# A change to a kernel

A Trainium2 kernel in raw Bass. Each change is traced through the code before it is run; then its result is given, and at the end why.

## The inputs

From the reference program:

~~~python
D_MODEL = 1024
BATCH = 1
SEQ = 128
DEPTH = 2
DEC_BATCH = 1
DEC_SEQ = 512
PAST_LEN = 128
GRID_W = 64
D_MIX = 1024
EPS = 1e-6
MLA_HEADS = 4
Q_LORA = 256
KV_LORA = 128
QK_NOPE = 64
QK_ROPE = 32
V_HEAD = 64
MLA_OUT = MLA_HEADS * V_HEAD
ROPE_THETA = 10000.0
ROPE_FREQS = QK_ROPE // 4
MLA_SCALE = (QK_NOPE + QK_ROPE) ** -0.5
ATTN_BLOCK = 128
SSD_HEADS = 8
SSD_HEADDIM = 64
SSD_INNER = SSD_HEADS * SSD_HEADDIM
SSD_GROUPS = 2
SSD_DSTATE = 64
SSD_CONV = 5
SSD_CHUNK = 128
SSD_CONV_DIM = SSD_INNER + 2 * SSD_GROUPS * SSD_DSTATE
CM_CH = 256
CM_KERNEL = 31
PEER_HEADS = 8
PEER_NKEYS = 128
PEER_EXPERTS = PEER_NKEYS * PEER_NKEYS
PEER_QDIM = 256
PEER_TOPK = 16
PEER_BLOCK = 128
IN_DIM = Q_LORA + KV_LORA + QK_ROPE + SSD_INNER + SSD_CONV_DIM + 2 * SSD_HEADS + 2 * CM_CH
kernel_name = 'hybrid_mla_ssd_conformer_peer_diffusion_step'
~~~

The reference program's inputs, by name, type and shape:

~~~text
x_prompt: float32 [1, 128, 1024]
x_sample: float32 [1, 512, 1024]
cache_ckv: float32 [1, 2, 128, 128]
cache_kpe: float32 [1, 2, 128, 32]
state_ssm: float32 [1, 2, 2, 8, 64, 64]
c: float32 [1, 1024]
c_ctx: float32 [1024]
norm1_g: float32 [2, 1024]
norm2_g: float32 [2, 1024]
w_ada: float32 [2, 1024, 6144]
b_ada: float32 [2, 6144]
w_in: float32 [2, 1024, 2224]
q_norm_g: float32 [2, 256]
w_uq: float32 [2, 256, 384]
kv_norm_g: float32 [2, 128]
w_ukv: float32 [2, 128, 512]
ssd_conv_w: float32 [2, 5, 768]
ssd_conv_b: float32 [2, 768]
ssd_dt_bias: float32 [2, 2, 8]
ssd_a_log: float32 [2, 2, 8]
ssd_d: float32 [2, 8]
ssd_norm_g: float32 [2, 512]
cm_dw_w: float32 [2, 31, 256]
cm_dw_b: float32 [2, 256]
cm_ln_g: float32 [2, 256]
cm_ln_b: float32 [2, 256]
w_out: float32 [2, 1024, 1024]
peer_wq: float32 [2, 1024, 2048]
peer_keys: float32 [2, 2, 128, 128]
peer_u: float32 [2, 16384, 1024]
peer_v: float32 [2, 16384, 1024]
final_g: float32 [1024]
~~~

## The kernel

This version passes the check below. Parts that the changes do not touch are left out, as marked.

~~~python
import itertools
from contextlib import ExitStack
import numpy as np
import concourse.bass as bass
from concourse import mybir
ALU = mybir.AluOpType
ACT = mybir.ActivationFunctionType
AX = mybir.AxisListType
F32 = mybir.dt.float32
U32 = mybir.dt.uint32
I32 = mybir.dt.int32
P = 128
D = 1024
DC = D // P
L = 2
GROUP_BLOCKS = (1, 4)
FIRST_BLOCK = (0, 1)
NBLK = 5
KV_BLOCKS = (1, 5)
EPS = 1e-6
Q_LORA, KV_LORA, ROPE = 256, 128, 32
HEADS, NOPE, VH = 4, 64, 64
QK = NOPE + ROPE
MLA_SCALE = float(QK) ** -0.5
SH, SP_, SN, SG = 8, 64, 64, 2
INNER = SH * SP_
SCONV = 5
XBC = INNER + 2 * SG * SN
XCH = XBC // P
CM = 256
CMK = 31
IN_DIM = Q_LORA + KV_LORA + ROPE + INNER + XBC + 2 * SH + 2 * CM
OFF_Z = Q_LORA + KV_LORA + ROPE
OFF_X = OFF_Z + INNER
OFF_DT = OFF_X + XBC
OFF_G = OFF_DT + 2 * SH
TOK = OFF_Z + 2 * SH
PH, NK, TOPK = 8, 128, 16
NEXP = NK * NK
SLOTS = PH * TOPK
RING, SPARE = 5, 4
DIAGS, DOTS = 4, 16
WU = 256
NW = 3
AHEAD = 5
ARENA = 16392
ADA_UNITS = 6 * D // WU
IN_UNITS, OUT_UNITS, PQ_UNITS = 9, D // WU, 2048 // WU
GROUP_UNITS = IN_UNITS + OUT_UNITS + PQ_UNITS
LAYER_UNITS = ADA_UNITS + 2 * GROUP_UNITS
def unit_buffers():
    place, before, turn = [], [], []
    used, times = {}, {}
    for n in range(2 * LAYER_UNITS):
        ring = range(NW + (AHEAD if n < ADA_UNITS else 0))
        j = min(ring, key=lambda x: used.get(x, -1))
        place.append(j)
        before.append(used.get(j, -1))
        turn.append(times.get(j, 0) + 1)
        used[j], times[j] = n, turn[-1]
    return place, before, turn
UNIT_AT, UNIT_BEFORE, UNIT_TURN = unit_buffers()
PAR = {}
# ... lines 64 to 68 left out
NPAR = _at
COLS = PAR["kvg"][0]
ROWS = NPAR - COLS
C_ID, C_UI, C_LI, C_LS, C_US, C_ONE, C_IOTA = range(7)
FULL_COUNTS = {
    "mod": (ADA_UNITS, 0), "modT": (16, 0),
    "n1": (2, 8), "pa": (2, 8), "pz": (2, 8), "px": (6, 6), "pg": (4, 4),
    "xt": (5, 5), "ct": (1, 4), "cT": (1, 4),
    "cs": (1, 4), "cb": (1, 4), "dd": (4, 16), "y": (2, 8), "yo": (2, 8), "st": (2, 8), "yT": (1, 4),
    "at": (1, 4), "kn": (4, 8), "v": (1, 5), "q": (1, 4), "qT": (1, 4),
    "sc": (4, 32), "pT": (4, 32), "o": (4, 16), "aT": (1, 4),
    "wo": (4, 16), "n2": (2, 8), "pq": (16, 16), "ps": (4, 16), "ht": (2, 8),
}
def ssd_steps(g):
    nb = GROUP_BLOCKS[g]
    return [(i % 2, i // 2 if i % 2 == 0 else nb - 1 - i // 2) for i in range(2 * nb)]
def attn_steps(g):
    return [(b, h) for b in range(GROUP_BLOCKS[g]) for h in range(HEADS)]
def key_segments(g):
    return [(0, P)] if g == 0 else [(0, P), (P, 512)]
def mod_steps():
    out, turned, waiting = [], 0, None
    for u in range(ADA_UNITS):
        out.append(("mod", u, u))
        if waiting is not None:
            out.append(("modT", turned, waiting))
            turned, waiting = turned + 1, None
        if (u // 4) not in (2, 5):
            waiting = u
    return out
def points(*runs):
    return {(stage, i): rows for stage, instances, rows in runs for i in instances}
BESIDE_SAMPLE = points(("n1", [7], 2), ("pa", range(4), 2), ("pa", range(4, 8), 1), ("px", range(6), 1),
                       ("pg", range(4), 1), ("conv", [5], 4), ("taps", range(4, 30, 5), 2), ("cT", [3], 4), ("st", range(8), 3), ("yT", [3], 3), ("v", [4], 3),
                       ("head", range(0, 24, 2), 2), ("head", range(1, 24, 2), 1), ("wo", range(16), 1), ("n2", [7], 3), ("pq", range(8), 2))
BESIDE_PROMPT = points(("mod", range(24), 2), ("n1", [1], 3), ("pa", range(2), 2), ("pz", range(2), 2), ("px", range(6), 1),
# ... lines 105 to 107 left out
HALF = PH // 2
CHOICE = 14
SECOND_AT, GATES_AT = 30, 122
def slot_buffers():
    place, before, turn = [], [], []
    used, times = {}, {}
    for n in range(L * NBLK):
        b = n % NBLK - 1
        alone = b >= 0 and (b < 3 or n // NBLK == L - 1)
        ring = range(RING + (min(b + 2, SPARE) if alone else 0))
        for k in range(SLOTS):
            j = min(ring, key=lambda x: used.get(x, -1))
            place.append(j)
            before.append(used.get(j, -1))
            turn.append(times.get(j, 0) + 1)
            used[j], times[j] = n * SLOTS + k, turn[-1]
    return place, before, turn
SLOT_AT, SLOT_BEFORE, SLOT_TURN = slot_buffers()
class Beside:
    LAST = SLOTS + 2
    def __init__(self, run):
        self.run, self.n, self.m, self.points, self.choice = run, None, self.LAST + 1, {}, {}
    def start(self, n, at_points, choice=None):
        self.n, self.m, self.points, self.choice = n, 0 if choice is None else -CHOICE, at_points, choice
    def advance(self):
        if self.m >= 0:
            self.run(self.n, self.m)
        elif self.m + CHOICE in self.choice:
            self.choice[self.m + CHOICE]()
        self.m += 1
    def point(self, stage, i):
        for _ in range(self.points.get((stage, i), 0)):
            if self.m <= self.LAST:
                self.advance()
    def rest(self):
        while self.m <= self.LAST:
            self.advance()
def in_tiles(g):
    nb = GROUP_BLOCKS[g]
    return ([("pa", i) for i in range(2 * nb)]
            + [("px", 0), ("px", 1), ("px", 2), ("xt", 0), ("px", 3), ("xt", 1), ("px", 4), ("xt", 2), ("px", 5), ("xt", 3),
               ("pg", 0), ("xt", 4), ("pg", 1), ("pg", 2), ("pg", 3)])
def with_taps(g, ahead):
    n = 2 * GROUP_BLOCKS[g]
    out = [("pz", i) for i in range(min(ahead, n))]
    for k in range(CMK):
        if k % 3 == 2 and ahead + k // 3 < n:
            out.append(("pz", ahead + k // 3))
        out.append(("taps", k))
    return out
def in_unit(s, i, nb):
    return {"pa": i // nb, "px": 2 + i // 2, "pg": 5 + i // 2, "pz": 7 + i // nb}[s]
POINTS_AT = {("xt", 0): [("px", 0)], ("xt", 1): [("px", 1)], ("xt", 2): [("px", 2)], ("xt", 3): [("px", 3)], ("xt", 4): [("px", 4)],
             ("pg", 1): [("px", 5), ("pg", 0)], ("pg", 2): [("pg", 1)], ("pg", 3): [("pg", 2), ("pg", 3), ("conv", 5)]}
def psum_order():
    out = []
    for l in range(L):
        out += [(s, l, 0, i) for s, i, _ in mod_steps()]
        for g in range(2):
# ... lines 167 to 186 left out
                        out += [("pT", l, g, (b * HEADS + h - 1) * seg + s) for s in range(seg)]
                    if h >= 2:
                        out.append(("o", l, g, b * HEADS + h - 2))
                out.append(("aT", l, g, b))
            out += [("wo", l, g, i) for i in range(OUT_UNITS * nb)]
            out += [("n2", l, g, i) for i in range(2 * nb)]
            out += [("pq", l, g, i) for i in range(8)] + [(s, l, g, i) for s in ("ht", "ps") for i in range(2)]
            out += [("pq", l, g, i) for i in range(8, 16)] + [("ps", l, g, 2), ("ps", l, g, 3)]
            for b in range(1, nb):
                out += [("ht", l, g, 2 * b), ("ht", l, g, 2 * b + 1)]
                out += [("ps", l, g, 4 * b + i) for i in range(4)]
    return out
def build(nc, x_in, ckvT_c, kpeT_c, h0, condT, w_ada, b_ada, w_in, w_uq, w_ukv, w_out, w_pq, keysT, uv, par, row, consts,
# ... lines 200 to 202 left out
    BANKS = 6
    with ExitStack() as ctx:
        def sb(name, shape, dt=F32):
            return ctx.enter_context(nc.sbuf_tensor(name, shape, dt))
        class Stage:
            def __init__(self, name, n=(1, 1), step=1):
                self.sem = ctx.enter_context(nc.semaphore(name))
                self.n, self.step = n, step
            def at(self, l, g=0, i=0):
                return self.sem, (l * sum(self.n) + (self.n[0] if g else 0) + i + 1) * self.step
        acc = ctx.enter_context(nc.psum_tensor("expert_acc", [P, 2, 512], F32))
        rot = ctx.enter_context(nc.psum_tensor("rotating", [P, BANKS, 512], F32))
        full = {s: Stage(f"{s}_full", n) for s, n in FULL_COUNTS.items()}
        free = {s: Stage(f"{s}_drained", n) for s, n in FULL_COUNTS.items()}
        def tile(s, l, g, i):
            return rot[:, place[(s, l, g, i)] % BANKS, :]
        X = sb("x", [P, NBLK, D])
        hT = sb("hT", [P, DC, 512])
        W = sb("w_ring", [P, NW, DC, WU])
        UV_ring = sb("uv_ring", [P, RING, 2 * D])
        G = sb("gates", [P, 5, D])
        C = sb("const_mats", [P, 7, P])
# ... lines 225 to 234 left out
        ex = sb("decays", [P, 4, 48])
        aneg = sb("a_neg", [P, 16])
        idxs = sb("expert_index", [P, 2, SLOTS], U32)
        gat = sb("expert_gate", [P, 2, SLOTS])
        dots = sb("u_dot", [P, DOTS])
        gel = sb("gelu", [P, DOTS])
        diag = sb("diag", [P, DIAGS, P])
        bn = sb("conv_norm_stats", [P, 4, 8])
        htok_p = sb("prompt_rows", [P, D])
        arena = sb("arena", [P, ARENA])
        used = [0]
        def at(off, *shape, dt=F32):
            n = int(np.prod(shape))
            used[0] = max(used[0], off + n)
            assert off + n <= ARENA, off + n
            a = arena[:, off:off + n]
            if dt is not F32:
                a = a.bitcast(dt)
            if len(shape) > 1:
                names = " ".join(f"d{i}" for i in range(len(shape)))
                a = a.rearrange(f"p ({names}) -> p {names}", **{f"d{i}": s for i, s in enumerate(shape)})
            return a
# ... lines 257 to 259 left out
        def mixer_tiles(g):
            if g == 0:
# ... lines 262 to 271 left out
                QT = [at(12164 + k * 512, HEADS, P) for k in range(2)]
# ... lines 273 to 275 left out
                PT = [at(6276 + k * P, 1, P) for k in range(2)]
# ... lines 277 to 280 left out
            else:
# ... lines 282 to 284 left out
                BC = at(6336, 2, 512)
# ... lines 286 to 301 left out
                KT = at(1728, HEADS, 640)
                V = at(4288, 5, HEADS * VH)
                QT = [at(5568 + k * 512, HEADS, P) for k in range(2)]
# ... lines 305 to 309 left out
                PT = [at(10496 + k * 640, 5, P) for k in range(2)]
# ... lines 311 to 316 left out
        UV = [UV_ring[:, j, :] for j in range(RING)] + [at(2 * D * j, 2 * D) for j in range(SPARE)]
# ... lines 318 to 328 left out
        htok = [at(13584, D), at(ARENA - 512 - D, D)]
        psum_out = at(ARENA - 512, 512)
        w_loaded = [ctx.enter_context(nc.semaphore(f"w_loaded{k}")) for k in range(NW + AHEAD)]
        WB = [W[:, k] for k in range(NW)] + [UV_ring[:, k, :].rearrange("p (c n) -> p c n", c=DC) for k in range(AHEAD)]
# ... lines 333 to 371 left out
        s_pup = Stage("peer_added", (1, 4))
        s_fin = ctx.enter_context(nc.semaphore("final_rows_ready"))
        s_nfs = ctx.enter_context(nc.semaphore("final_scaled"))
        s_fg = Stage("final_g_loaded", step=16)
        s_gat = [ctx.enter_context(nc.semaphore(f"rows_gathered{j}")) for j in range(RING + SPARE)]
        s_dot = ctx.enter_context(nc.semaphore("u_dotted"))
        s_gel = ctx.enter_context(nc.semaphore("gelu_done"))
        s_dg = ctx.enter_context(nc.semaphore("diag_ready"))
        s_vs = ctx.enter_context(nc.semaphore("v_summed"))
        dve_chain = ctx.enter_context(nc.semaphore("dve_chain"))
        act_chain = ctx.enter_context(nc.semaphore("act_chain"))
        pool_chain = ctx.enter_context(nc.semaphore("pool_chain"))
        class Chain:
            def __init__(self, eng, sem):
                self.eng, self.sem, self.n = eng, sem, 0
            def __call__(self, ins):
                self.n += 1
                ins.then_inc(self.sem, 1)
                self.eng.wait_ge(self.sem, self.n)
        def gate_tile(l, which, g):
            return 3 + l % 2 if (which, g) == (1, 1) else 2 * which + g
        def blk(l, g, b):
            return l * NBLK + FIRST_BLOCK[g] + b
        def w_unit(l, g, kind, u):
            n = l * LAYER_UNITS
            if kind == "ada":
                return n + u
            return n + ADA_UNITS + g * GROUP_UNITS + {"in": 0, "out": IN_UNITS, "pq": IN_UNITS + OUT_UNITS}[kind] + u
# ... lines 400 to 419 left out
        def _(sp):
# ... lines 421 to 427 left out
            def load_w(n, src):
                if UNIT_BEFORE[n] >= 0:
                    sp.wait_ge(*unit_left(UNIT_BEFORE[n]))
                for k in range(2):
                    sp.dma_start(WB[UNIT_AT[n]][:, 4 * k:4 * k + 4, :],
                                 src[512 * k:512 * k + 512, :].rearrange("(c p) n -> p c n", p=P)).then_inc(w_loaded[UNIT_AT[n]], 16)
            for l in range(L):
# ... lines 435 to 451 left out
                for g in range(2):
# ... lines 453 to 484 left out
                    for u in range(PQ_UNITS):
                        load_w(w_unit(l, g, "pq", u), w_pq[l, :, u * WU:(u + 1) * WU])
            sp.wait_ge(*s_pup.at(L - 1, 1, 3))
            sp.dma_start(at(2 * D, D), final_g.rearrange("(a n) -> a n", a=1).broadcast_to([P, D])).then_inc(s_fg.sem, 16)
            for n in range(NBLK):
                sp.wait_ge(s_fin, n + 1)
                sp.dma_start(y_out[n * P:(n + 1) * P, :], X[:, n, :]).then_inc(s_out.sem, 16)
            sp.wait_ge(s_out.sem, NBLK * 16)
            sp.wait_ge(*s_mout.at(L - 1))
        @block.gpsimd
        def _(pool):
            for l in range(L):
                for g in range(2):
                    for b in range(GROUP_BLOCKS[g]):
                        n = blk(l, g, b)
                        for k in range(SLOTS):
                            m = n * SLOTS + k
                            j = SLOT_AT[m]
                            if k == 0:
                                pool.wait_ge(*s_idx.at(l, g, 2 * b))
                                if g:
                                    pool.wait_ge(*full["ps"].at(l, 1, min(4 * b + 7, 15)))
                            elif g and k == SLOTS // 2:
                                pool.wait_ge(*s_idx.at(l, g, 2 * b + 1))
                            if SLOT_BEFORE[m] >= 0:
                                pool.wait_ge(s_vs, SLOT_BEFORE[m] + 1)
                            pool.indirect_dma_start(out=UV[j], out_offset=None, in_=uv,
                                                    in_offset=bass.IndirectOffsetOnAxis(ap=idxs[:, n % 2, k:k + 1], axis=0)).then_inc(s_gat[j], 16)
        @block.tensor
        def _(pe):
            fills = iter(order)
            def fill(s, l, g, i):
                assert next(fills) == (s, l, g, i), (s, l, g, i)
                n = place[(s, l, g, i)]
                if n >= BANKS:
                    old = order[n - BANKS]
                    pe.wait_ge(*free[old[0]].at(*old[1:]))
                return rot[:, n % BANKS, :]
            def weights(l, g, kind, u):
                n = w_unit(l, g, kind, u)
                pe.wait_ge(w_loaded[UNIT_AT[n]], 32 * UNIT_TURN[n])
                return WB[UNIT_AT[n]]
            def done(ins, s):
                ins.then_inc(full[s].sem, 1)
            def turn(out, src):
                return pe.transpose(out, src, C[:, C_ID, :])
            def norm_T(s, l, g):
                for b in range(GROUP_BLOCKS[g]):
                    pe.wait_ge(*s_xn[s].at(l, g, b))
                    for half in range(2):
                        t = fill(s, l, g, 2 * b + half)
                        for c in range(4):
                            k = 4 * half + c
                            ins = turn(t[:, c * P:(c + 1) * P], xn[b % 2][:, k * P:(k + 1) * P])
                        done(ins, s)
            def add_v(n, k):
                m = n * SLOTS + k
                if n and k == 0:
                    pe.wait_ge(s_pup.sem, n)
                pe.wait_ge(s_dg, m + 1)
                for half in range(2):
                    ins = pe.matmul(acc[:, half, :], diag[:, m % DIAGS, :], UV[SLOT_AT[m]][:, D + 512 * half:D + 512 * half + 512],
                                    start=(k == 0), stop=(k == SLOTS - 1), skip_group_check=True)
                ins.then_inc(s_vs, 1)
            def add_beside(n, m):
                if 2 <= m <= SLOTS + 1:
                    add_v(n, m - 2)
            beside = Beside(add_beside)
            pe.wait_ge(s_const.sem, 16 * 7)
            for l in range(L):
                pe.wait_ge(*s_cond.at(l))
                for s, i, u in mod_steps():
                    if s == "mod":
                        w = weights(l, 0, "ada", u)
# ... lines 559 to 569 left out
                for g in range(2):
                    (tokA, zs, xtok, BC, Cz, yacc, xbcT, hcv, cacc, tz, th, ctok, ctmp, vtmp, Em, xdt, xdec, gm, Sbd, ytmp, KT, V, QT, ckvT, cqT, kp96, qtok, Pm, PT, attn, rtmp, otmp, junk) = mixer_tiles(g)
                    nb = GROUP_BLOCKS[g]
                    T = nb * P
# ... lines 574 to 730 left out
                            done(ins, "wo")
                            beside.point("wo", u * nb + b)
                    norm_T("n2", l, g)
                    beside.point("n2", 2 * nb - 1)
                    pe.wait_ge(*free["n2"].at(l, g, 2 * nb - 1))
                    def score_block(b, first=0, last=4):
                        for half in range(0 if first else 2):
                            t = fill("ht", l, g, 2 * b + half)
                            for c in range(4):
                                ins = turn(t[:, c * P:(c + 1) * P], hT[:, 4 * half + c, b * P:(b + 1) * P])
                            done(ins, "ht")
                        for k in range(first, last):
                            t = fill("ps", l, g, 4 * b + k)
                            for m in range(4):
                                ins = pe.matmul(t[:, m * P:(m + 1) * P], qT[:, b, 4 * k + m, :],
                                                keys[:, m % 2, :], start=True, stop=True)
                            done(ins, "ps")
                    for u in range(PQ_UNITS):
# ... lines 749 to 756 left out
                        if u == 3:
                            pe.wait_ge(*free["pq"].at(l, g, 7))
                            score_block(0, 0, 2)
                    pe.wait_ge(*free["pq"].at(l, g, 15))
                    score_block(0, 2, 4)
                    beside.rest()
                    if g == 0:
                        beside.start(blk(l, 0, 0), BESIDE_SAMPLE, {})
                        continue
                    for b in range(nb):
                        if b + 1 < nb:
                            score_block(b + 1)
                        n = blk(l, g, b)
                        if b + 1 == nb and l + 1 < L:
# ... lines 771 to 775 left out
        def _(act):
            chain = Chain(act, act_chain)
            def tile_of(s, l, g, i):
                act.wait_ge(*full[s].at(l, g, i))
                return tile(s, l, g, i)
            def norm_rows(s, l, g, rows):
# ... lines 782 to 789 left out
                for b in range(nb):
                    if b >= 2:
                        act.wait_ge(*full[s].at(l, g, 2 * (b - 2) + 1))
                    nc.scalar.activation(xn[b % 2], rows(b), ACT.Copy, scale=st[:, 24 + b:25 + b]).then_inc(s_xn[s].sem, 1)
            def gelu(n, k):
                m = n * SLOTS + k
                act.wait_ge(s_dot, m + 1)
                nc.scalar.activation(gel[:, m % DOTS:m % DOTS + 1], dots[:, m % DOTS:m % DOTS + 1], ACT.Gelu).then_inc(s_gel, 1)
            def gelu_beside(n, m):
                if m < SLOTS:
                    gelu(n, m)
            beside = Beside(gelu_beside)
            act.wait_ge(s_const.sem, 16 * 7)
            act.wait_ge(s_x.sem, 16)
            for l in range(L):
                nc.scalar.activation(sc_c[:, 1], sc_c[:, 0], ACT.Tanh, scale=0.5).then_inc(s_condt.sem, 1)
                chain(nc.scalar.activation(aneg[:], pr[:, l, slice(*PAR["alog"])], ACT.Exp))
                for u in range(ADA_UNITS):
                    beside.point("mod", u)
                for g in range(2):
                    (tokA, zs, xtok, BC, Cz, yacc, xbcT, hcv, cacc, tz, th, ctok, ctmp, vtmp, Em, xdt, xdec, gm, Sbd, ytmp, KT, V, QT, ckvT, cqT, kp96, qtok, Pm, PT, attn, rtmp, otmp, junk) = mixer_tiles(g)
                    nb = GROUP_BLOCKS[g]
                    T = nb * P
                    seg = len(key_segments(g))
                    if g:
                        if l:
                            act.wait_ge(s_pup.sem, blk(l, 0, 0))
                    elif l:
                        act.wait_ge(*s_gate.at(l - 1, 1, 7))
                        act.wait_ge(s_vs, blk(l - 1, 1, 3) * SLOTS)
                    norm_rows("n1", l, g, lambda b: X[:, FIRST_BLOCK[g] + b, :])
                    beside.point("n1", 2 * nb - 1)
                    def silu_tanh(c):
                        act.wait_ge(*s_cconv.at(l, g, c))
                        if c >= 2:
                            act.wait_ge(*s_silu.at(l, g, c - 2))
                        nc.scalar.activation(th[c % 2][:, 0:T], ctmp[c % 2][:, 0:T] if c < 4 else BC[:, c - 4, 0:T],
                                             ACT.Tanh).then_inc(s_ctanh.sem, 1)
# ... lines 828 to 900 left out
                    KO = P if g else 0
                    for b in range(nb):
                        t = tile_of("at", l, g, b)
# ... lines 904 to 909 left out
                        ins.then_inc(free["at"].sem, 1)
                    segs = key_segments(g)
                    for h in range(HEADS):
                        for k, (lo, w_) in enumerate(segs):
                            t = tile_of("kn", l, g, h * seg + k)
                            nc.scalar.activation(KT[0:64, h, lo:lo + w_], t[0:64, 0:w_], ACT.Copy).then_inc(free["kn"].sem, 1)
                    beside.point("v", KV_BLOCKS[g] - 1)
                    for b in range(nb):
                        t = tile_of("q", l, g, b)
                        if b >= 2:
                            act.wait_ge(*full["qT"].at(l, g, b - 2))
                        nc.scalar.activation(qtok[b % 2], t[:, 0:HEADS * QK], ACT.Copy).then_inc(free["q"].sem, 1)
                        t = tile_of("qT", l, g, b)
                        if b >= 2:
                            act.wait_ge(*full["sc"].at(l, g, (b - 1) * HEADS * seg - 1))
                        nc.scalar.activation(QT[b % 2][0:QK].rearrange("p h m -> p (h m)"), t[0:QK, :], ACT.Copy).then_inc(free["qT"].sem, 1)
                        for h in range(HEADS + 2):
                            if h >= HEADS:
# ... lines 928 to 942 left out
                        nc.scalar.activation(hT[:, 0:2, b * P:(b + 1) * P], t[:, 0:256].rearrange("p (j m) -> p j m", j=2),
                                             ACT.Copy).then_inc(free["aT"].sem, 1)
                    for i in range(OUT_UNITS * nb):
                        beside.point("wo", i)
                    act.wait_ge(*free["wo"].at(l, g, OUT_UNITS * nb - 1))
                    act.wait_ge(*s_mout.at(l))
                    norm_rows("n2", l, g, lambda b: X[:, FIRST_BLOCK[g] + b, :])
                    beside.point("n2", 2 * nb - 1)
                    act.wait_ge(*free["n2"].at(l, g, 2 * nb - 1))
                    def drain_scores(b, first=0, last=4):
                        for half in range(0 if first else 2):
                            t = tile_of("ht", l, g, 2 * b + half)
                            if b >= 2 and half == 0:
                                act.wait_ge(s_dot, (blk(l, g, b) - 1) * SLOTS)
                            nc.scalar.activation((htok[b % 2] if g else htok_p[:])[:, 512 * half:512 * half + 512], t, ACT.Copy).then_inc(free["ht"].sem, 1)
                        for k in range(first, last):
                            t = tile_of("ps", l, g, 4 * b + k)
                            if b and k == 0:
                                act.wait_ge(*s_idx.at(l, g, 2 * b - 1))
                            nc.scalar.activation(scs[:, 4 * k:4 * k + 4, :].rearrange("p s n -> p (s n)"), t, ACT.Copy).then_inc(free["ps"].sem, 1)
                    def gate_exp(i, heads=slice(0, PH), l=l, g=g):
                        act.wait_ge(*s_bsub.at(l, g, i))
                        nc.scalar.activation(bv[:, heads], bv[:, heads], ACT.Exp).then_inc(s_bexp.sem, 1)
                    for i in range(16):
                        t = tile_of("pq", l, g, i)
                        nc.scalar.activation(qT[:, 0:nb, i, :], t[:, 0:T].rearrange("p (b m) -> p b m", b=nb), ACT.Copy).then_inc(free["pq"].sem, 1)
                        beside.point("pq", i)
                        if i == 7:
# ... lines 971 to 977 left out
                    for b in range(nb):
# ... lines 979 to 984 left out
                        for k in range(SLOTS):
# ... lines 986 to 989 left out
                            if b + 1 < nb and k == GATES_AT:
                                gate_exp(2 * b + 2, slice(0, HALF))
                                gate_exp(2 * b + 3, slice(HALF, PH))
            act.wait_ge(s_pup.sem, L * NBLK)
            for n in range(NBLK):
                chain(nc.scalar.activation(at(3 * D, D), X[:, n, :], ACT.Square, accum_out=st[:, n:n + 1]))
            act.wait_ge(s_fg.sem, 16)
            nc.scalar.activation(at(3 * D, 1), st[:, 0:1], ACT.Copy).then_inc(s_nfs, 1)
        @block.vector
        def _(dve):
            chain = Chain(dve, dve_chain)
            V_ = nc.vector
            def tile_of(s, l, g, i):
                dve.wait_ge(*full[s].at(l, g, i))
                return tile(s, l, g, i)
            def par_(l, name, i=0, n=1):
                a = PAR[name][0] + i
                return pr[:, l, a:a + n]
            def rsqrt(out, src, scale):
                k = src.shape[1]
                v, t = nw[:, 0, 0:k], nw[:, 1, 0:k]
                chain(V_.tensor_scalar(v, src, scale, EPS, ALU.mult, ALU.add))
                chain(V_.tensor_scalar(out.bitcast(I32), v.bitcast(I32), -0.5, 1597463007.0, ALU.mult, ALU.add))
                for _ in range(3):
                    chain(V_.tensor_tensor(t, out, out, ALU.mult))
                    chain(V_.tensor_tensor(t, t, v, ALU.mult))
                    chain(V_.tensor_scalar(t, t, -0.5, 1.5, ALU.mult, ALU.add))
                    chain(V_.tensor_tensor(out, out, t, ALU.mult))
            def norm_cols(s, l, g, shift, scale):
                nb = GROUP_BLOCKS[g]
                dve.wait_ge(*s_ss[s].at(l, g))
# ... lines 1021 to 1025 left out
                        for c in range(4):
                            k = 4 * half + c
                            ins = V_.tensor_scalar(hT[:, k, b * P:(b + 1) * P], t[:, c * P:(c + 1) * P],
                                                   modc[:, scale, k, g:g + 1], modc[:, shift, k, g:g + 1], ALU.mult, ALU.add)
                        ins.then_inc(free[s].sem, 1)
            def rows_of(n):
                return htok[(n % NBLK - 1) % 2] if n % NBLK else htok_p[:]
            def dot(n, k):
                m = n * SLOTS + k
                j = SLOT_AT[m]
                dve.wait_ge(s_gat[j], SLOT_TURN[m] * 16)
                V_.tensor_tensor_reduce(UV[j][:, 0:D], UV[j][:, 0:D], rows_of(n), 1.0, 0.0, ALU.mult, ALU.add,
                                        dots[:, m % DOTS:m % DOTS + 1]).then_inc(s_dot, 1)
            def weigh(n, k):
                m = n * SLOTS + k
                if m >= DIAGS:
                    dve.wait_ge(s_vs, m - DIAGS + 1)
                dve.wait_ge(s_gel, m + 1)
                V_.tensor_scalar(diag[:, m % DIAGS, :], C[:, C_ID, :], gat[:, n % 2, k:k + 1], gel[:, m % DOTS:m % DOTS + 1],
                                 ALU.mult, ALU.mult).then_inc(s_dg, 1)
            def add_peer(n):
                g = 1 if n % NBLK else 0
                tmp = psum_out if g else htok_p[:, 0:512]
                dve.wait_ge(s_vs, (n + 1) * SLOTS)
                for k in range(2):
                    x = X[:, n % NBLK, 512 * k:512 * k + 512]
                    chain(V_.tensor_tensor(tmp, acc[:, k, :], G[:, gate_tile(n // NBLK, 1, g), 512 * k:512 * k + 512], ALU.mult))
                    ins = V_.tensor_tensor(x, x, tmp, ALU.add)
                    if k == 0:
                        chain(ins)
                ins.then_inc(s_pup.sem, 1)
            def dot_beside(n, m):
                if m < SLOTS:
                    dot(n, m)
                if 1 <= m <= SLOTS:
                    weigh(n, m - 1)
                if m == SLOTS + 2:
                    add_peer(n)
            beside = Beside(dot_beside)
            dve.wait_ge(s_const.sem, 16 * 7)
            dve.wait_ge(s_x.sem, 16)
# ... lines 1067 to 1070 left out
            for l in range(L):
                if l:
                    dve.wait_ge(*full["ht"].at(l - 1, 1, 7))
                dve.wait_ge(*s_condt.at(l))
                chain(V_.scalar_tensor_tensor(sc_c[:, 1], sc_c[:, 1], 1.0, sc_c[:, 0], ALU.add, ALU.mult))
# ... lines 1076 to 1107 left out
                for g in range(2):
                    (tokA, zs, xtok, BC, Cz, yacc, xbcT, hcv, cacc, tz, th, ctok, ctmp, vtmp, Em, xdt, xdec, gm, Sbd, ytmp, KT, V, QT, ckvT, cqT, kp96, qtok, Pm, PT, attn, rtmp, otmp, junk) = mixer_tiles(g)
                    nb = GROUP_BLOCKS[g]
                    T = nb * P
# ... lines 1112 to 1116 left out
                    def gate_z(i):
                        u, b = i // nb, i % nb
                        dve.wait_ge(*s_ztanh.at(l, g, i))
                        V_.scalar_tensor_tensor(zs[:, b, u * WU:(u + 1) * WU], tz[i % 2], 1.0, tile("pz", l, g, i)[:, 0:WU],
                                                ALU.add, ALU.mult).then_inc(free["pz"].sem, 1)
                        beside.point("pz", i)
# ... lines 1123 to 1212 left out
                    def heads(x):
                        return x.rearrange("p (h m) -> p h m", h=SH)
# ... lines 1215 to 1220 left out
                    def decay_rows(i):
                        d, b = steps[i]
                        if i >= 2:
                            dve.wait_ge(*full["y"].at(l, g, i - 2))
                        V_.tensor_tensor(Em[i % 2], C[:, C_LI if d else C_UI, :].unsqueeze(1).broadcast_to([P, SH, P]),
                                         dtt[:, 1, b, 8 * d:8 * d + 8].unsqueeze(2).broadcast_to([P, SH, P]), ALU.mult).then_inc(s_arow.sem, 1)
# ... lines 1227 to 1275 left out
                    def rotate(x, b, n):
                        t1, t2 = rtmp[:, 0, 0:n, :], rtmp[:, 1, 0:n, :]
                        V_.tensor_tensor(t1, x, rp[:, b, 0, :].unsqueeze(1).broadcast_to([P, n, ROPE]), ALU.mult)
                        chain(V_.tensor_tensor(t2, x, rp[:, b, 1, :].unsqueeze(1).broadcast_to([P, n, ROPE]), ALU.mult))
                        return t1, t2
                    def halves(x, k):
                        return x.rearrange("p n (a s f) -> p n a s f", a=2, s=2)[:, :, :, k, :]
# ... lines 1283 to 1348 left out
                        t = tile_of("wo", l, g, i)
                        x = X[:, FIRST_BLOCK[g] + b, u * WU:(u + 1) * WU]
                        chain(V_.tensor_tensor(otmp[i % 2], t[:, 0:WU], G[:, gate_tile(l, 0, g), u * WU:(u + 1) * WU], ALU.mult))
                        V_.tensor_tensor(x, x, otmp[i % 2], ALU.add).then_inc(free["wo"].sem, 1)
# ... lines 1353 to 1355 left out
                    def choose(b, h0=0, h1=PH, grain=16, l=l, g=g):
# ... lines 1357 to 1360 left out
                        def best(dst, at_, src, rows):
                            for n, r in enumerate(rows):
                                ins = V_.max(dst[:, r, at_], src(r))
                                if n % grain == grain - 1 and n + 1 < len(rows):
                                    yield
                            chain(ins)
                        def where(dst, val, at_, src, rows):
                            for n, r in enumerate(rows):
                                ins = V_.max_index(dst[:, r, at_], val[:, r, at_], src(r))
                                if n % grain == grain - 1 and n + 1 < len(rows):
                                    yield
                            chain(ins)
                        def strike(val, src, rows):
                            for n, r in enumerate(rows):
                                ins = V_.match_replace(src(r), val[:, r, lo], src(r), -3.0e38)
                                if n % grain == grain - 1 and n + 1 < len(rows):
                                    yield
                            chain(ins)
# ... lines 1379 to 1383 left out
                        def match(s):
                            chain(V_.tensor_tensor(cd, C[:, C_IOTA, 0:TOPK].unsqueeze(1).unsqueeze(1).broadcast_to(full4),
                                                   bif[:, s, hs].unsqueeze(3).broadcast_to(full4), ALU.is_equal))
                        def look_up(s):
                            chain(V_.tensor_tensor(cd, cd, f4[:, hs, s, :].unsqueeze(2).broadcast_to(full4), ALU.mult))
                            chain(V_.tensor_reduce(pick[:, s, hs], cd, AX.X, ALU.add))
# ... lines 1390 to 1429 left out
                        if blk(l, g, b) >= 2 and h0 == 0:
                            dve.wait_ge(s_vs, (blk(l, g, b) - 1) * SLOTS)
                        V_.tensor_tensor(ix[:, hs], pick[:, 0, hs], pick[:, 1, hs], ALU.add).then_inc(s_idx.sem, 1)
                        chain(V_.tensor_copy(gsum[:, 0, hs], bv[:, hs, 0]))
                        V_.tensor_tensor(bv[:, hs], bv[:, hs], gsum[:, 0, hs].unsqueeze(2).broadcast_to([P, h1 - h0, TOPK]), ALU.subtract).then_inc(s_bsub.sem, 1)
                    def gates(b, i, h0=0, h1=PH, l=l, g=g):
                        hs = slice(h0, h1)
                        dve.wait_ge(*s_bexp.at(l, g, i))
                        chain(V_.tensor_reduce(gsum[:, 0, hs], bv[:, hs], AX.X, ALU.add))
                        chain(V_.reciprocal(gsum[:, 1, hs], gsum[:, 0, hs]))
                        V_.tensor_tensor(gat[:, blk(l, g, b) % 2, :].rearrange("p (h k) -> p h k", h=PH)[:, hs], bv[:, hs],
                                         gsum[:, 1, hs].unsqueeze(2).broadcast_to([P, h1 - h0, TOPK]), ALU.mult).then_inc(s_gate.sem, 1)
                        dve.wait_ge(*s_gate.at(l, g, i))
                    first_half = choose(0, 0, HALF) if g else iter(())
                    for i in range(16):
                        beside.point("pq", i)
                        if i >= 8:
                            next(first_half, None)
                            next(first_half, None)
                    dve.wait_ge(*free["pq"].at(l, g, 15))
                    beside.rest()
                    if g == 0:
                        dve.wait_ge(*free["ht"].at(l, 0, 1))
                        prompt_choice = choose(0)
                        beside.start(blk(l, 0, 0), BESIDE_SAMPLE, {
                            **{k: (lambda of=prompt_choice: next(of, None)) for k in range(CHOICE - 2)},
                            CHOICE - 1: lambda gates=gates: gates(0, 0)})
                        continue
                    gates(0, 0, 0, HALF)
                    for b in range(nb):
                        n = blk(l, g, b)
                        dve.wait_ge(*free["ht"].at(l, g, 2 * b + 1))
                        if b + 1 == nb and l + 1 < L:
                            add_peer(n - 1)
# ... lines 1464 to 1487 left out
def kernel(**t):
# ... lines 1489 to 1494 left out
    def cols(x, chunks):
        return x.reshape(L, chunks, P).transpose(0, 2, 1)
# ... lines 1497 to 1509 left out
    ins = {
        "x_in": np.concatenate([a["x_prompt"][0], a["x_sample"][0]], axis=0),
        "ckvT_c": a["cache_ckv"][0].transpose(0, 2, 1), "kpeT_c": a["cache_kpe"][0].transpose(0, 2, 1),
        "h0": a["state_ssm"][0].reshape(L, 2, SG, 4, SP_, SN).transpose(0, 1, 2, 5, 3, 4).reshape(L, 2, P, 256),
        "condT": np.stack([a["c_ctx"], a["c"][0]]).reshape(2, DC, P).transpose(2, 1, 0),
        "w_ada": a["w_ada"], "b_ada": a["b_ada"], "w_in": a["w_in"], "w_uq": a["w_uq"], "w_ukv": a["w_ukv"],
# ... lines 1516 to 1523 left out
    for name, x in ins.items():
        arrays[name] = np.ascontiguousarray(x)
        args[name] = nc.dram_tensor(name, arrays[name].shape, mb.dt.from_np(arrays[name].dtype), kind="ExternalInput").ap()
    for name, shape in outs.items():
        args[name] = nc.dram_tensor(name, shape, mb.dt.float32, kind="ExternalOutput").ap()
# ... lines 1529 to 1534 left out
~~~

## The check

Each version is built for the chip and then run in the instruction-level simulator with its race detector on. The run must end, and the outputs must be finite and agree with the reference within bounds. A version can fail by a data race, a semaphore race, a deadlock, NaN or inf, wrong values, a read of memory that it has not written, or a refusal by the build. The simulator fills memory that was never written with NaN and refuses most reads of bytes that still belong to an earlier tile.

## Change 1, to the kernel above

~~~diff
--- before.py
+++ after.py
@@ -77,7 +77,7 @@
     "cs": (1, 4), "cb": (1, 4), "dd": (4, 16), "y": (2, 8), "yo": (2, 8), "st": (2, 8), "yT": (1, 4),
     "at": (1, 4), "kn": (4, 8), "v": (1, 5), "q": (1, 4), "qT": (1, 4),
     "sc": (4, 32), "pT": (4, 32), "o": (4, 16), "aT": (1, 4),
-    "wo": (4, 16), "n2": (2, 8), "pq": (16, 16), "ps": (4, 16), "ht": (2, 8),
+    "wo": (4, 16), "n2": (2, 8), "pq": (16, 16), "ps": (4, 16), "ht": (0, 8),
 }
 def ssd_steps(g):
     nb = GROUP_BLOCKS[g]
@@ -123,6 +123,10 @@
             used[j], times[j] = n * SLOTS + k, turn[-1]
     return place, before, turn
 SLOT_AT, SLOT_BEFORE, SLOT_TURN = slot_buffers()
+def summed_by_pool(n):
+    return n % NBLK == 0
+def diag_turn(n, k):
+    return sum(SLOTS for x in range(n) if not summed_by_pool(x)) + k
 class Beside:
     LAST = SLOTS + 2
     def __init__(self, run):
@@ -190,7 +194,7 @@
                 out.append(("aT", l, g, b))
             out += [("wo", l, g, i) for i in range(OUT_UNITS * nb)]
             out += [("n2", l, g, i) for i in range(2 * nb)]
-            out += [("pq", l, g, i) for i in range(8)] + [(s, l, g, i) for s in ("ht", "ps") for i in range(2)]
+            out += [("pq", l, g, i) for i in range(8)] + [(s, l, g, i) for s in (("ht", "ps") if g else ("ps",)) for i in range(2)]
             out += [("pq", l, g, i) for i in range(8, 16)] + [("ps", l, g, 2), ("ps", l, g, 3)]
             for b in range(1, nb):
                 out += [("ht", l, g, 2 * b), ("ht", l, g, 2 * b + 1)]
@@ -238,9 +242,10 @@
         gat = sb("expert_gate", [P, 2, SLOTS])
         dots = sb("u_dot", [P, DOTS])
         gel = sb("gelu", [P, DOTS])
+        weight = sb("pool_weight", [P, DOTS])
         diag = sb("diag", [P, DIAGS, P])
         bn = sb("conv_norm_stats", [P, 4, 8])
-        htok_p = sb("prompt_rows", [P, D])
+        pacc = sb("pool_sum", [P, D])
         arena = sb("arena", [P, ARENA])
         used = [0]
         def at(off, *shape, dt=F32):
@@ -377,6 +382,8 @@
         s_dot = ctx.enter_context(nc.semaphore("u_dotted"))
         s_gel = ctx.enter_context(nc.semaphore("gelu_done"))
         s_dg = ctx.enter_context(nc.semaphore("diag_ready"))
+        s_pw = ctx.enter_context(nc.semaphore("pool_weight_ready"))
+        s_prow = ctx.enter_context(nc.semaphore("rows_in_psum"))
         s_vs = ctx.enter_context(nc.semaphore("v_summed"))
         dve_chain = ctx.enter_context(nc.semaphore("dve_chain"))
         act_chain = ctx.enter_context(nc.semaphore("act_chain"))
@@ -493,13 +500,29 @@
             sp.wait_ge(*s_mout.at(L - 1))
         @block.gpsimd
         def _(pool):
+            def add_row(n, k):
+                m = n * SLOTS + k
+                if k == 0:
+                    if n:
+                        pool.wait_ge(s_pup.sem, n)
+                    nc.gpsimd.memset(pacc[:], 0.0).then_inc(pool_chain, 1)
+                    pool.wait_ge(pool_chain, sum(summed_by_pool(x) for x in range(n + 1)))
+                else:
+                    pool.wait_ge(s_vs, m)
+                pool.wait_ge(s_pw, sum(SLOTS for x in range(n) if summed_by_pool(x)) + k + 1)
+                nc.gpsimd.scalar_tensor_tensor(pacc[:], UV[SLOT_AT[m]][:, D:2 * D], weight[:, m % DOTS:m % DOTS + 1], pacc[:],
+                                               ALU.mult, ALU.add).then_inc(s_vs, 1)
             for l in range(L):
                 for g in range(2):
                     for b in range(GROUP_BLOCKS[g]):
                         n = blk(l, g, b)
+                        added = 0
                         for k in range(SLOTS):
                             m = n * SLOTS + k
                             j = SLOT_AT[m]
+                            while summed_by_pool(n) and n * SLOTS + added <= SLOT_BEFORE[m]:
+                                add_row(n, added)
+                                added += 1
                             if k == 0:
                                 pool.wait_ge(*s_idx.at(l, g, 2 * b))
                                 if g:
@@ -510,6 +533,9 @@
                                 pool.wait_ge(s_vs, SLOT_BEFORE[m] + 1)
                             pool.indirect_dma_start(out=UV[j], out_offset=None, in_=uv,
                                                     in_offset=bass.IndirectOffsetOnAxis(ap=idxs[:, n % 2, k:k + 1], axis=0)).then_inc(s_gat[j], 16)
+                        while summed_by_pool(n) and added < SLOTS:
+                            add_row(n, added)
+                            added += 1
         @block.tensor
         def _(pe):
             fills = iter(order)
@@ -541,14 +567,23 @@
                 m = n * SLOTS + k
                 if n and k == 0:
                     pe.wait_ge(s_pup.sem, n)
-                pe.wait_ge(s_dg, m + 1)
+                pe.wait_ge(s_dg, diag_turn(n, k) + 1)
                 for half in range(2):
-                    ins = pe.matmul(acc[:, half, :], diag[:, m % DIAGS, :], UV[SLOT_AT[m]][:, D + 512 * half:D + 512 * half + 512],
+                    ins = pe.matmul(acc[:, half, :], diag[:, diag_turn(n, k) % DIAGS, :], UV[SLOT_AT[m]][:, D + 512 * half:D + 512 * half + 512],
                                     start=(k == 0), stop=(k == SLOTS - 1), skip_group_check=True)
                 ins.then_inc(s_vs, 1)
             def add_beside(n, m):
-                if 2 <= m <= SLOTS + 1:
+                if 2 <= m <= SLOTS + 1 and not summed_by_pool(n):
                     add_v(n, m - 2)
+            def rows_to_psum(n, b):
+                if n:
+                    if summed_by_pool(n - 1):
+                        pe.wait_ge(s_dot, n * SLOTS)
+                    else:
+                        pe.wait_ge(s_pup.sem, n)
+                for c in range(DC):
+                    ins = turn(acc[:, c // 4, (c % 4) * P:(c % 4 + 1) * P], hT[:, c, b * P:(b + 1) * P])
+                ins.then_inc(s_prow, 1)
             beside = Beside(add_beside)
             pe.wait_ge(s_const.sem, 16 * 7)
             for l in range(L):
@@ -734,7 +769,7 @@
                     beside.point("n2", 2 * nb - 1)
                     pe.wait_ge(*free["n2"].at(l, g, 2 * nb - 1))
                     def score_block(b, first=0, last=4):
-                        for half in range(0 if first else 2):
+                        for half in range(0 if first or not g else 2):
                             t = fill("ht", l, g, 2 * b + half)
                             for c in range(4):
                                 ins = turn(t[:, c * P:(c + 1) * P], hT[:, 4 * half + c, b * P:(b + 1) * P])
@@ -761,6 +796,7 @@
                     score_block(0, 2, 4)
                     beside.rest()
                     if g == 0:
+                        rows_to_psum(blk(l, 0, 0), 0)
                         beside.start(blk(l, 0, 0), BESIDE_SAMPLE, {})
                         continue
                     for b in range(nb):
@@ -795,9 +831,16 @@
                 m = n * SLOTS + k
                 act.wait_ge(s_dot, m + 1)
                 nc.scalar.activation(gel[:, m % DOTS:m % DOTS + 1], dots[:, m % DOTS:m % DOTS + 1], ACT.Gelu).then_inc(s_gel, 1)
+            def weigh(n, k):
+                m = n * SLOTS + k
+                act.wait_ge(s_gel, m + 1)
+                nc.scalar.activation(weight[:, m % DOTS:m % DOTS + 1], gel[:, m % DOTS:m % DOTS + 1], ACT.Copy,
+                                     scale=gat[:, n % 2, k:k + 1]).then_inc(s_pw, 1)
             def gelu_beside(n, m):
                 if m < SLOTS:
                     gelu(n, m)
+                    if summed_by_pool(n):
+                        weigh(n, m)
             beside = Beside(gelu_beside)
             act.wait_ge(s_const.sem, 16 * 7)
             act.wait_ge(s_x.sem, 16)
@@ -950,11 +993,11 @@
                     beside.point("n2", 2 * nb - 1)
                     act.wait_ge(*free["n2"].at(l, g, 2 * nb - 1))
                     def drain_scores(b, first=0, last=4):
-                        for half in range(0 if first else 2):
+                        for half in range(0 if first or not g else 2):
                             t = tile_of("ht", l, g, 2 * b + half)
                             if b >= 2 and half == 0:
                                 act.wait_ge(s_dot, (blk(l, g, b) - 1) * SLOTS)
-                            nc.scalar.activation((htok[b % 2] if g else htok_p[:])[:, 512 * half:512 * half + 512], t, ACT.Copy).then_inc(free["ht"].sem, 1)
+                            nc.scalar.activation(htok[b % 2][:, 512 * half:512 * half + 512], t, ACT.Copy).then_inc(free["ht"].sem, 1)
                         for k in range(first, last):
                             t = tile_of("ps", l, g, 4 * b + k)
                             if b and k == 0:
@@ -1029,7 +1072,7 @@
                                                    modc[:, scale, k, g:g + 1], modc[:, shift, k, g:g + 1], ALU.mult, ALU.add)
                         ins.then_inc(free[s].sem, 1)
             def rows_of(n):
-                return htok[(n % NBLK - 1) % 2] if n % NBLK else htok_p[:]
+                return acc[:].rearrange("p a n -> p (a n)") if summed_by_pool(n) else htok[(n % NBLK - 1) % 2]
             def dot(n, k):
                 m = n * SLOTS + k
                 j = SLOT_AT[m]
@@ -1041,12 +1084,16 @@
                 if m >= DIAGS:
                     dve.wait_ge(s_vs, m - DIAGS + 1)
                 dve.wait_ge(s_gel, m + 1)
-                V_.tensor_scalar(diag[:, m % DIAGS, :], C[:, C_ID, :], gat[:, n % 2, k:k + 1], gel[:, m % DOTS:m % DOTS + 1],
+                V_.tensor_scalar(diag[:, diag_turn(n, k) % DIAGS, :], C[:, C_ID, :], gat[:, n % 2, k:k + 1], gel[:, m % DOTS:m % DOTS + 1],
                                  ALU.mult, ALU.mult).then_inc(s_dg, 1)
             def add_peer(n):
                 g = 1 if n % NBLK else 0
-                tmp = psum_out if g else htok_p[:, 0:512]
                 dve.wait_ge(s_vs, (n + 1) * SLOTS)
+                if summed_by_pool(n):
+                    chain(V_.tensor_tensor(pacc[:], pacc[:], G[:, gate_tile(n // NBLK, 1, g), :], ALU.mult))
+                    V_.tensor_tensor(X[:, n % NBLK, :], X[:, n % NBLK, :], pacc[:], ALU.add).then_inc(s_pup.sem, 1)
+                    return
+                tmp = psum_out
                 for k in range(2):
                     x = X[:, n % NBLK, 512 * k:512 * k + 512]
                     chain(V_.tensor_tensor(tmp, acc[:, k, :], G[:, gate_tile(n // NBLK, 1, g), 512 * k:512 * k + 512], ALU.mult))
@@ -1057,7 +1104,7 @@
             def dot_beside(n, m):
                 if m < SLOTS:
                     dot(n, m)
-                if 1 <= m <= SLOTS:
+                if 1 <= m <= SLOTS and not summed_by_pool(n):
                     weigh(n, m - 1)
                 if m == SLOTS + 2:
                     add_peer(n)
@@ -1449,7 +1496,7 @@
                     dve.wait_ge(*free["pq"].at(l, g, 15))
                     beside.rest()
                     if g == 0:
-                        dve.wait_ge(*free["ht"].at(l, 0, 1))
+                        dve.wait_ge(s_prow, l + 1)
                         prompt_choice = choose(0)
                         beside.start(blk(l, 0, 0), BESIDE_SAMPLE, {
                             **{k: (lambda of=prompt_choice: next(of, None)) for k in range(CHOICE - 2)},
~~~

### Trace

1. Hunks in order.
- `FULL_COUNTS["ht"]` becomes (0, 8).
- `summed_by_pool` (n = 0, 5) and `diag_turn` are added.
- `psum_order` drops the prompt's two `ht` fills.
- SBUF `weight` is added, and `pacc` replaces `htok_p` at the same [P, D].
- Semaphores `s_pw` and `s_prow` are added.
- Pool gets `add_row` (memset, `scalar_tensor_tensor`, `s_vs`), run between gathers and after them.
- PE: `add_v` indexes `diag` by `diag_turn`, skips n = 0 and 5, and `rows_to_psum` fills `acc`.
- PE and ACT skip `ht` for g = 0; ACT gains `weigh`.
- DVE: `rows_of` gives `acc`, `weigh` uses `diag_turn`, `add_peer` uses `pacc`, and the prompt waits on `s_prow`.

2. `ht` counts. `at` gives `l * 8 + i + 1`, from 1 to 16. Fills, drains and the order list drop the same two prompt entries per layer. The printed waits `full["ht"].at(l - 1, 1, 7)` and `free["ht"].at(l, g, 2 * b + 1)` are for g = 1: value 8 at l = 1, and values 2 to 16. `fill` still waits for the sixth entry before it, so the shifted banks stay guarded. Part of `psum_order` is left out. The counts close.

3. Diag ring. n = 1, k = 0 has turn 0, slot 0, and PE waits `s_dg` >= 1, the first increment. n = 4, k = 127 has turn 511. n = 6, k = 0 has turn 512 and slot 0. Could slot 0 still be in use by turn 508, which is m = 636? DVE waits `s_vs` >= 768 - 4 + 1 = 765, which covers it. A middle trip, n = 2, k = 3, has turn 131, m = 259; its predecessor is m = 255, and the wait is 256. The ring closes.

4. `s_vs` now has two incrementing engines. Pool gives 1 to 128, PE 129 to 640, Pool 641 to 768, PE 769 to 1280. Can PE start early? `if n and k == 0: pe.wait_ge(s_pup.sem, n)` asks for 1 at n = 1, and `add_peer(0)` follows `s_vs` >= 128. Can Pool start early at n = 5? It waits `s_pup` >= 5 before the memset. The two phases are ordered, so no wait can be met by a foreign increment.

5. Pool's own order. The memset raises `pool_chain` to 1, then 2 at n = 5, and the printed sum asks for exactly that; the Pool block has no other use of this counter. For k > 0 `pool.wait_ge(s_vs, m)` waits for the preceding read-modify-write of `pacc`. The Trainium skill's GPSIMD page says that cross-core dependencies need waits; here every dependent pair has one.

6. Pool loop, n = 0. k = 0 to 4 have `SLOT_BEFORE` -1 and gather only. k = 5 has before = 0: `add_row(0, 0)` runs, then the wait for `s_vs` >= 1, then the gather. k = 64 adds row 59. k = 127 adds row 122, and the tail adds 123 to 127. At n = 5 the ring is again 5, since n = 4 at l = 0 is not alone. The first five predecessors are 635 to 639, below 640, so no early add occurs. Row 640 is added at k = 5.

7. Deadlock? Dot m needs gather m, hence row m - 5, hence ACT step m - 5, hence dot m - 5. ACT does `gelu` and `weigh` in the same step, and neither waits on PE. The old path needed ACT step m - 5 as well as PE. No added edge points forward. `add_peer` needs row 127, which needs only ACT step 127. The cycle suspicion closes.

8. `weight`, `gel` and `dots` have 16 slots. Can ACT overwrite `weight[m % 16]` before Pool reads it? `gelu(m + 16)` waits for dot m + 16, whose gather was issued after row m + 11 completed. Across n = 0 to 1, spare slots have no predecessor, but Pool issues those gathers after `add_row(0, 127)` passed its `s_pw` >= 128 wait, so every `weigh` read of `gel` has completed. At n = 5 `s_pw` is asked for 128 + k + 1, which matches.

9. `gat` read on ACT. Who orders it after DVE's write? `gates` ends with `dve.wait_ge(*s_gate.at(l, g, i))`, and prompt dots come after `CHOICE - 1`. ACT waits on `s_dot`. Reuse at n = 2 and n = 7 follows the wait `s_vs` >= 128 and 768 in `choose`, whose printed line is that wait. The scale operand is [P, 1] and `ACT.Copy` takes it as in `norm_rows`.

10. V halves. Does Pool read UV before the gather lands? `s_pw` follows gelu, dot and the `s_gat` wait at 16 per turn. Dot writes only columns 0:D, while Pool reads D:2D. Regathering needs `s_vs` for the old slot. Closed.

11. `acc` as rows. Eight transposes of `hT` give columns c * 128, filling both 2 KiB banks in row order. PE has already waited for `free["n2"]`. At n = 5 it waits `s_pup` >= 5, after both gated reads in `add_peer(4)`. Can that hang? PE has finished `beside.rest()`, so row 639 is issued, and DVE reaches its own rest without needing `s_prow`. DVE then waits 1 or 2 on `s_prow`; by the Trainium skill's TensorE page matmuls complete in order, so the last transpose covers all eight.

12. Does anything overwrite the rows while they are read? The next `acc` writer is `add_v` of n = 1 or 6, behind `s_pup` 1 or 6. Rotating fills use other banks. Does the next `hT` write overtake the transposes? DVE's later norm follows its `s_prow` wait. Each transpose is an independent result, so bits cleared in a bank lose no data, as the Trainium skill's PSUM page states.

13. Operand legality. DVE's dot has one PSUM input, UV in SBUF, and SBUF outputs, so the one-PSUM-input limit holds. It spans two contiguous banks; the Trainium skill's advanced-details page permits reading several banks in one instruction. Pool's new instructions touch only UV, `weight` and `pacc`, all SBUF. The Trainium skill does not say whether GpSimd takes `scalar_tensor_tensor`, so a build risk remains. Growth is 64 bytes per partition and two semaphores; the total cannot be formed from the printed lines.

14. `add_peer` for n = 0 and 5. It waits `s_vs` >= 128 or 768, scales `pacc` with a chained wait, adds to X, and increments `s_pup` once, as before. The memset at n = 5 comes behind `s_pup` >= 5. The sum over k starts at zero and covers all 128 rows, with weight gel * gat, the old diagonal value.

15. Weighing. No printed line gives a race, hang or wrong value. The riskiest new access is DVE reading the rows in `acc`; `dve.wait_ge(s_prow, l + 1)` and the `s_pup` waits close it. The forecast is a pass, with the Pool instruction's acceptance by the build as the main remaining doubt.

Verdict before the run: it passes the check (chance of passing: 77 in 100).

### Result

The version was refused by the build.

~~~text
ValueError: I-621: Engine Pool is invalid for TensorScalarPtr instruction. Must be DVE. A scalar_tensor_tensor runs only on the Vector engine (DVE), and the compiler refuses the program. Use nc.vector.scalar_tensor_tensor
  line 1576, in kernel: build(nc, **args)
  line 501, in build: @block.gpsimd
  line 524, in _: add_row(n, added)
  line 513, in add_row: nc.gpsimd.scalar_tensor_tensor(pacc[:], UV[SLOT_AT[m]][:, D:2 * D], weight[:, m % DOTS:m % DOTS + 1], pacc[:],
~~~

## Trying a fix

The build refuses the `nc.gpsimd.scalar_tensor_tensor` in `add_row`. It lowers to TensorScalarPtr, and I-621 says that this form must run on DVE. Lines 513 and 524 of the message lead to the change's own Pool code, at its first `add_row(n, added)`; step 13 raised this doubt, but the verdict dismissed it. The sum stays on Pool here, so this repair forms weight times V half, then adds it to `pacc`, with instructions that Pool accepts. Two `tensor_tensor` calls do so, with the weight column broadcast over D. The product can replace `UV` columns D:2D, which nobody else reads for n = 0 and 5. The add reads the product, so a `pool_chain` wait must separate them. The memset's printed count would then be wrong at n = 5, so one `Chain` counts both.

~~~diff
--- before.py
+++ after.py
@@ -501,4 +501,5 @@
         @block.gpsimd
         def _(pool):
+            chain = Chain(pool, pool_chain)
             def add_row(n, k):
                 m = n * SLOTS + k
@@ -506,11 +507,11 @@
                     if n:
                         pool.wait_ge(s_pup.sem, n)
-                    nc.gpsimd.memset(pacc[:], 0.0).then_inc(pool_chain, 1)
-                    pool.wait_ge(pool_chain, sum(summed_by_pool(x) for x in range(n + 1)))
+                    chain(nc.gpsimd.memset(pacc[:], 0.0))
                 else:
                     pool.wait_ge(s_vs, m)
                 pool.wait_ge(s_pw, sum(SLOTS for x in range(n) if summed_by_pool(x)) + k + 1)
-                nc.gpsimd.scalar_tensor_tensor(pacc[:], UV[SLOT_AT[m]][:, D:2 * D], weight[:, m % DOTS:m % DOTS + 1], pacc[:],
-                                               ALU.mult, ALU.add).then_inc(s_vs, 1)
+                v = UV[SLOT_AT[m]][:, D:2 * D]
+                chain(nc.gpsimd.tensor_tensor(v, v, weight[:, m % DOTS:m % DOTS + 1].broadcast_to([P, D]), ALU.mult))
+                nc.gpsimd.tensor_tensor(pacc[:], pacc[:], v, ALU.add).then_inc(s_vs, 1)
             for l in range(L):
                 for g in range(2):
~~~

Pool now runs only memset and `tensor_tensor`. `pool_chain` reaches 129 after n = 0 and 258 after n = 5, each increment waited for at once. `s_vs` still rises once per row, after the add, so a regather follows the last use of the product. No space is added. The remaining risk is a fault behind the refusal: the PE, ACT and DVE blocks had not been built, and a left-out line may still name `htok_p`. A pass is likelier. Chance of passing: 77 in 100.

The patched version passed the check.

The run confirms that Pool's two `tensor_tensor` calls build and the outputs agree; nothing was run on a chip. The patch cures the fault, giving up the fused instruction. "the verdict dismissed it": step 15 kept it as "the main remaining doubt". "only memset and `tensor_tensor`": Pool still issues `indirect_dma_start`. "must separate them": the add reads what the product wrote, so a wait or an explicit drain belongs between them; no run omitted that wait.

## Why change 1 failed

Whether an engine accepts an instruction is a rule of its own, apart from where the operands lie. The rule comes from the build's message; all three tensors being in SBUF does not satisfy it. Before the change, the printed calls to this operation went through `V_`, which is `nc.vector`, and the Pool block issued only `indirect_dma_start` and waits, so the question could not arise there.

On a chip. The build refuses this version, so no program exists and nothing reaches a chip.

The trace in hindsight. Step 13 reached the call and stopped at "so a build risk remains". It checked the memory of the operands and left the engine of the instruction as a residual doubt, which step 15 kept while forecasting a pass.

The printed code gave a warning: the kept calls to `scalar_tensor_tensor` are `V_` calls, and before the change Pool only issued gathers, so no printed line showed arithmetic on Pool that builds. The GPSIMD page speaks of `TENSOR_TENSOR` and `memset` on that engine, and the Vector page names `scalar_tensor_tensor`; that was a hint, not a rule.

Other counts recheck: turn 508 is m = 636, `add_row(0, 0)` precedes the gather of k = 5, and row 640 is added at k = 5 of n = 5. The failing version never ran them; the patched version keeps these orders and passed. Step 6's ring of 5 at n = 5 is right, but its reason is not: `b` is -1 there, so `alone` is false whatever n = 4 is. That n = 4 is not alone explains the predecessors 635 to 639. Step 5's `pool_chain` values of 1 and 2 hold only for the failing version, since the patched version also counts the products.

To carry over. When a change moves arithmetic to Pool, check that each new opcode is accepted on that engine, separately from where its operands lie: `scalar_tensor_tensor` runs only on DVE, while a `tensor_tensor` multiply and a `tensor_tensor` add were accepted on Pool.
